# A change to a kernel

A Trainium2 kernel in raw Bass. Each change is traced through the code before it is run; then its result is given, and at the end why.

## The inputs

From the reference program:

~~~python
D_MODEL = 2048
BATCH = 1
SEQ = 256
DEPTH = 1
GRID_W = 64
CTX_LEN = 256
MIX_WIDTH = D_MODEL
DA_HEADS = 8
DA_QK_DIM = 64
DA_V_DIM = 2 * DA_QK_DIM
DA_WIDTH = DA_HEADS * DA_V_DIM
NA_HEADS = 8
NA_HEAD_DIM = 128
NA_WIDTH = NA_HEADS * NA_HEAD_DIM
NA_WIN_ROWS = 8
NA_WIN_COLS = 16
Q_BLOCK = 128
ROPE_BASE = 10000.0
NORM_EPS = 1e-6
SUBLN_EPS = 1e-5
IN_COLS = 4 * DA_WIDTH + 4 * NA_WIDTH
NA_OFF = 4 * DA_WIDTH
CHUNK = 64
D_MIX = D_MODEL
D_CONV = D_MIX // 2
D_MLSTM = D_MIX - D_CONV
CONV_K = 3
M_HEADS = 8
M_HEAD_DIM = D_MLSTM // M_HEADS
D_IN = 3 * D_CONV + 4 * D_MLSTM + 2 * M_HEADS
PEER_HEADS = 8
N_KEYS = 128
N_EXPERTS = N_KEYS * N_KEYS
PEER_TOPK = 16
PEER_QDIM = 256
PEER_HALF = PEER_QDIM // 2
PEER_BLOCK = 128
ALPHA = (2 * DEPTH) ** 0.25
BETA = (8 * DEPTH) ** -0.25
LN_EPS = 1e-5
_drawn_inputs = setup_inputs
def setup_inputs(seed=0):
    out = dict(first_inputs(seed))
    for name, value in second_inputs(seed + 1).items():
        if name != "x":
            out[name + "_2"] = value
    return out
def setup_inputs(seed=0):
    import zlib
    import numpy as np
    out = dict(_drawn_inputs(seed))
    spreads = {}
    factors = {'norm_g': 8.0,
     'b_mod': 3.572,
     'lam_q1': 8.0,
     'lam_k1': 8.0,
     'lam_q2': 3.851,
     'lam_k2': 8.0,
     'subln_g': 8.0,
     'rpb': 8.0,
     'ln_in_b_2': 4.67,
     'conv_b_2': 8.0,
     'mh_norm_g_2': 5.159,
     'ln1_b_2': 5.065,
     'ln2_b_2': 5.616}
    for name, (base, spread) in spreads.items():
        noise = np.random.default_rng([zlib.crc32(name.encode()), seed]).standard_normal(out[name].shape)
        drawn = base * np.exp(spread * noise) if base else spread * noise
        out[name] = __import__('jax').numpy.asarray(drawn.astype(out[name].dtype))
    for name, factor in factors.items():
        out[name] = (out[name] * factor).astype(out[name].dtype)
    return out
~~~

## The kernel

This version passes the check below. Parts that the changes do not touch are left out, as marked.

~~~python
import concourse.bass as bass
from concourse import mybir
from contextlib import ExitStack, contextmanager
T = 256
D = 2048
P = 128
KT = D // P
TT = T // P
WA = 1024
HEADS = 8
SLAB = 1024
LAMBDA_INIT = 0.2
MASKED = -1e30
# ... lines 14 to 20 stand in the diff
C_KEEP, C_ALL = 512, 1224
H_OFFSET = 212960
@contextmanager
def loop(eng, count, step=1):
    with eng.Fori(0, count // step) as i:
        yield i * step if step > 1 else i
def peer_block_kernel(nc, io):
    F, R = mybir.dt.float32, mybir.dt.float32r
# ... lines 29 to 32 left out
    ds = bass.ds
    ctx = ExitStack()
    def lasting_sem(name):
        return ctx.enter_context(nc.semaphore(name))
    used, to_clear = [], []
    def sem(name):
        used.append(nc.alloc_semaphore(name=name))
        return used[-1]
# ... lines 41 to 51 left out
    with ctx:
        def keep(name, shape, dt=F):
            return ctx.enter_context(nc.sbuf_tensor(name, shape, dt))
        raw = keep("raw", [P, NRAW, SLAB])
        w_hi = [keep(f"w_hi{i}", [P, SLAB], R) for i in range(2)]
        w_lo = [keep(f"w_lo{i}", [P, SLAB], R) for i in range(2)]
        raw_ready = [lasting_sem(f"raw_ready{i}") for i in range(NRAW)]
        hi_ready = lasting_sem("hi_ready")
        lo_ready = lasting_sem("lo_ready")
        multiplied = lasting_sem("multiplied")
        HALVES = [slice(0, SLAB // 2), slice(SLAB // 2, SLAB)]
        def halves(reg, m):
            return 2 * m if reg is None else reg * 2 + 2 * m
        def past(reg, n, scale=1):
            return n if reg is None else (reg if scale == 1 else reg * scale) + n
        def pairs(eng, before, body, items=2 * HEADS):
# ... lines 68 to 74 left out
        def wait_multiplied(eng, reg, n):
            eng.wait_ge(multiplied, halves(reg, n) + 4)
        passed = lasting_sem("passed")
        def raw_wait(eng, slab):
            reg, off = slab
            if reg is None:
                eng.wait_ge(raw_ready[off % NRAW], 16 * (off // NRAW + 1))
            else:
                eng.wait_ge(raw_ready[off % NRAW], reg * 4 + 16 * (off // NRAW + 1))
        def load_slabs(sp, src, base, first, last):
            def one(reg, off):
                n = base + off if reg is None else reg + (base + off)
                src_at = off if reg is None else reg + off
                if base + off >= NRAW:
                    sp.wait_ge(lo_ready, n * 2 - 2 * (NRAW - 1))
                sp.dma_start(raw[:, off % NRAW, :], src(src_at)).then_inc(raw_ready[off % NRAW], 16)
            if last - first <= NRAW:
                for off in range(first, last):
                    one(None, off)
                return
            with loop(sp, last - first, NRAW) as i:
                for s in range(NRAW):
                    one(i, first + s)
        def round_slab(act, reg, m):
            raw_wait(act, (reg, m))
            for x, half in enumerate(HALVES):
                act.wait_ge(multiplied, halves(reg, m) + (x + 1))
                act.activation(w_hi[m % 2][:, half], raw[:, m % NRAW, half], ACT.Copy).then_inc(hi_ready, 1)
        def split_slab(dve, reg, m):
            for x, half in enumerate(HALVES):
                dve.wait_ge(hi_ready, halves(reg, m) + (x + 1))
                dve.tensor_tensor(w_lo[m % 2][:, half], raw[:, m % NRAW, half], w_hi[m % 2][:, half].bitcast(F),
                                  ALU.subtract).then_inc(lo_ready, 1)
        def carry(eng):
            eng.sem_inc(passed, 1)
        def mm3(pe, out, lhs, rhs, start, stop):
            pe.matmul(out, lhs[0], rhs[0], start=start, stop=False)
            pe.matmul(out, lhs[0], rhs[1], start=False, stop=False)
            return pe.matmul(out, lhs[1], rhs[0], start=False, stop=stop)
# ... lines 114 to 133 left out
        PS = ctx.enter_context(nc.psum_tensor("PS", [P, 8, 512], F))
        cst = keep("cst", [P, C_KEEP])
        ident = cst[:, C_IDENT:C_IDENT + P]
        h_dram = nc.dram_tensor("h_dram", (P, TT, D), F, kind="Internal").ap()
        x_tok = io["x"].rearrange("(t p) d -> p t d", p=P)
        g_dram = nc.dram_tensor("g_dram", (N_KEYS * N_KEYS * T, 1), F, kind="Internal").ap()
        g_blank = g_dram.rearrange("(i n c) o -> i n (c o)", n=8, c=N_KEYS * T // 8)
        g_by_row = g_dram.rearrange("(i j t) o -> i j (t o)", j=N_KEYS, t=T)
        g_blanked = lasting_sem("g_blanked")
# ... lines 143 to 149 left out
        def chain(eng, name):
            if name not in chains:
                chains[name] = [sem(name), 0]
            def step(instruction):
                chains[name][1] += 1
                instruction.then_inc(chains[name][0], 1)
# ... lines 156 to 161 stand in the diff
        src_in2 = lambda n: io["w_in2_s"][n]
        src_out2 = lambda n: io["w_out2_s"][n]
        src_wq = lambda n: io["wq_s"][n]
        src_u = lambda n: io["u_s"][n]
        v_view = io["v"].rearrange("(i j) (a c) -> (j a) i c", j=N_KEYS, a=2)
# ... lines 167 to 173 stand in the diff
        def transpose_in(pe, src, sem_src, copied, done, banks=(0, 1)):
# ... lines 175 to 193 left out
        h_buf = nc.alloc_sbuf_tensor_at("h_buf", [P, TT, D], F, offset=H_OFFSET)
# ... lines 195 to 207 left out
        with ExitStack() as first:
            def buf(name, shape, dt=F, where=first):
                return where.enter_context(nc.sbuf_tensor(name, shape, dt))
            csta = buf("csta", [P, C_ALL - C_KEEP])
            perm = csta[:, C_PERM - C_KEEP:C_PERM - C_KEEP + P]
# ... lines 213 to 219 stand in the diff
            late = first.enter_context(ExitStack())
            x_hi = buf("x_hi", [P, KT, 2 * T], R, late)
            x_lo = buf("x_lo", [P, KT, 2 * T], R, late)
            with ExitStack() as ph:
                xs = buf("xs", [P, 4, D], F, ph)
                xT = buf("xT", [P, KT, 2 * T], F, ph)
# ... lines 226 to 249 stand in the diff
                        sp.dma_start(cin[:, :, :], io["c_cols"]).then_inc(c_in, 16)
                        load_slabs(sp, src_mod, 0, 0, NRAW)
                        load_slabs(sp, src_mod, 0, NRAW, N_MOD)
                        load_slabs(sp, src_a, base["a"], 0, NRAW)
                    @blk.gpsimd
                    def _(pool):
# ... lines 256 to 260 left out
                        with loop(pool, KT) as k:
                            pool.wait_ge(x_round, k + 1)
                            pool.tensor_tensor(x_lo[:, k, :], xT[:, k, :], x_hi[:, k, :].bitcast(F), ALU.subtract)
                    @blk.scalar
                    def _(act):
                        for t in range(4):
                            act.dma_start(xs[:, t, :], io["x" if t < 2 else "ctx"][(t % 2) * P:(t % 2 + 1) * P, :])\
# ... lines 268 to 291 stand in the diff
                        for k in range(0, KT, 2):
                            act.wait_ge(tr, k + 1)
# ... lines 294 to 338 stand in the diff
                               .then_inc(rms_asked, 1)
                        for t in range(4):
                            dve.wait_ge(rms_given, t + 1)
# ... lines 342 to 349 stand in the diff
                        step(dve.tensor_tensor(lamp[:, :, :], lamv[:, 0:4:2, :], lamv[:, 1:4:2, :], ALU.mult))
                        dve.tensor_reduce(lam[:, 0:2], lamp[:, :, :], X, ALU.add).then_inc(lam_asked, 1)
# ... lines 352 to 413 stand in the diff
                            for t in range(4):
                                if k == 0:
# ... lines 416 to 424 stand in the diff
                src = src_a if n == "a" else src_b
                acc_free, copied, permuted, perm_free = (sem(f"{x}_{n}") for x in ("acc_free", "copied", "permuted", "perm_free"))
                staged = buf(f"staged_{n}", [P, 2, T], F, ph)
                roped = buf(f"roped_{n}", [P, 2, 2, T], F, ph)
                with stage() as blk:
# ... lines 430 to 438 left out
                    def _(act):
                        act.sem_inc(acc_free, 2)
                        for part, dst, width in ((0, q_sb, T), (1, k_sb, 2 * T)):
                            m1 = m0 + 16 * part
                            with loop(act, HEADS, 2) as j:
                                for u in range(2):
# ... lines 445 to 447 left out
                                    if not rope:
                                        act.activation(dst[:, j + u, :], PS[:, u, 0:width], ACT.Copy).then_inc(acc_free, 1)
                                        continue
                                    act.wait_ge(perm_free, j + (8 * part + u + 1))
                                    if part:
                                        act.activation(dst[:, j + u, T:2 * T], PS[:, u, T:2 * T], ACT.Copy)
                                    act.activation(staged[:, u, :], PS[:, u, 0:T], ACT.Copy).then_inc(acc_free, 1)
                        for part, dst, nt in ((2, v_sb, 4), (3, g_sb, 2)):
# ... lines 456 to 462 stand in the diff
                                                       ACT.Copy if part == 2 else ACT.Silu)
                                i.then_inc(copied, 1)
                    @blk.vector
                    def _(dve):
                        if rope:
                            dve.sem_inc(perm_free, 2)
                        step = chain(dve, f"dve_{n}")
                        rotated = sem(f"rotated_{n}")
                        for part, dst in ((0, q_sb), (1, k_sb)):
                            m1 = m0 + 16 * part
                            with loop(dve, HEADS, 2) as j:
                                for s in range(4):
                                    split_slab(dve, j * 2, m1 + s + 1)
                                for u in range(2 if rope else 0):
                                    dve.wait_ge(permuted, j + (8 * part + u + 1))
                                    dve.tensor_tensor(roped[:, u, 0, :], staged[:, u, :], cos_t, ALU.mult)
                                    dve.tensor_tensor(roped[:, u, 1, :], PS[:, 2 + u, 0:T], sin_t, ALU.mult).then_inc(rotated, 1)
# ... lines 480 to 486 stand in the diff
                        for part, cols in ((0, slice(0, T)), (1, slice(0, 2 * T))):
                            m1 = m0 + 16 * part
                            with loop(pe, HEADS, 2) as j:
                                for u in range(2):
                                    pe.wait_ge(acc_free, j + (8 * part + u + 1))
# ... lines 492 to 497 left out
                        for part, nt in ((2, 4), (3, 2)):
                            for c in range(2):
                                m1 = m0 + 16 * part + 8 * c
# ... lines 501 to 509 left out
            def attend_a(q_sb, k_sb, v_sb, g_sb, ph):
# ... lines 511 to 513 left out
                at_ = buf("at_a", [P, 2, 512], F, ph)
                atT = buf("atT_a", [P, 2, 512], F, ph)
                sm = buf("sm_a", [P, 2, 12], F, ph)
                junk = buf("junk_a", [P, P], F, ph)
                ss = buf("ss", [P, 3, HEADS, TT], F, ph)
                sub_g = buf("sub_g", [P, P], F, ph)
                names = ("head_in", "scores", "mx", "nm", "exps", "recips", "recl", "p1s", "attn", "attnT", "attnT_sb",
                         "pv", "o_out", "o_squared", "sub_g_in", "weighted", "mean", "root", "root_r")
# ... lines 522 to 539 stand in the diff
                        stage_head(None, 0)
# ... lines 541 to 549 left out
                    def _(pe):
                        def score(reg, e):
# ... lines 552 to 556 left out
                            for i in range(2):
                                r = slice(64 * i, 64 * i + 64)
                                last = pe.matmul(PS[:, 2 * t + i, :], qs[r, w, t * P:(t + 1) * P], ks[r, w, :],
                                                 start=True, stop=True)
# ... lines 561 to 568 stand in the diff
                            for c in range(4):
                                last = pe.transpose(PS[:, 4 + t, c * P:(c + 1) * P], at_[:, t, c * P:(c + 1) * P], ident)
# ... lines 571 to 584 stand in the diff
                        def maxima(reg, e):
# ... lines 586 to 609 left out
                            weigh(None, 0)
# ... lines 611 to 616 stand in the diff
                        dve.wait_ge(weighted, 1)
# ... lines 618 to 626 left out
                    def _(act):
                        act.preload_act_table(ACT.Exp)
                        def exponentials(reg, e):
                            t = e % 2
                            act.wait_ge(nm, past(reg, e + 1, 2))
                            for i in range(2):
                                act.activation(pr[t][:, i, :], PS[:, 2 * t + i, :], ACT.Exp, bias=sm[:, t, 2 + i:3 + i],
                                               scale=0.125, accum_out=sm[:, t, 4 + i:5 + i]).then_inc(exps, 1)
                        def item(reg, e):
                            t = e % 2
                            act.wait_ge(attnT, past(reg, e + 1, 2))
                            act.activation(atT[:, t, :], PS[:, 4 + t, :], ACT.Copy).then_inc(attnT_sb, 1)
                            act.wait_ge(pv, past(reg, e + 1, 2))
# ... lines 640 to 648 stand in the diff
                            exponentials(None, 0)
# ... lines 650 to 655 stand in the diff
                qs = buf("qs_b", [P, 2, T], F, ph)
                sc = buf("sc_b", [P, 2, 512], F, ph)
                at_ = buf("at_b", [P, 2, 512], F, ph)
                atT = buf("atT_b", [P, 2, 512], F, ph)
                sm = buf("sm_b", [P, 2, 4], F, ph)
                names = ("head_in", "scores", "biased", "mx", "exps", "recips", "attnT", "attnT_sb", "pv", "o_out")
                head_in, scores, biased, mx, exps, recips, attnT, attnT_sb, pv, o_out = (
                    sem("b_" + x) for x in names)
                scale = float(P) ** -0.5
                with stage() as blk:
# ... lines 666 to 709 left out
                        def add_bias(reg, e):
                            t = e % 2
                            dve.wait_ge(scores, past(reg, e + 1, 2))
                            dve.scalar_tensor_tensor(sc[:, t, 0:T], PS[:, t, 0:T], scale, bias[:, t, past(reg, e // 2), :],
                                                     ALU.mult, ALU.add)
                            dve.tensor_scalar(sc[:, t, T:2 * T], PS[:, t, T:2 * T], scale, None, ALU.mult).then_inc(biased, 1)
                            dve.wait_ge(biased, past(reg, e + 1, 2))
                            dve.tensor_reduce(sm[:, t, 0:1], sc[:, t, :], X, ALU.max, negate=True).then_inc(mx, 1)
# ... lines 718 to 731 left out
                    def _(act):
# ... lines 733 to 738 left out
                        def item(reg, e):
# ... lines 740 to 745 left out
                            feats = slice(head, head + P) if reg is None else ds(reg * P + head, P)
# ... lines 747 to 754 left out
            for n in ("a", "b"):
                with ExitStack() as ph:
                    q_sb = buf(f"q_{n}", [P, HEADS, T], F, ph)
                    k_sb = buf(f"k_{n}", [P, HEADS, 2 * T], F, ph)
                    v_sb = buf(f"v_{n}", [P, 4, WA], F, ph)
                    g_sb = buf(f"g_{n}", [P, TT, WA], F, ph)
# ... lines 761 to 767 stand in the diff
                                for r2 in range(2):
                                    r = 2 * t + r2
                                    pool.dma_start(bias[64 * r2:64 * r2 + 64, t, :, :],
# ... lines 771 to 782 stand in the diff
                        if n == "a":
                            attend_a(q_sb, k_sb, v_sb, g_sb, ph2)
# ... lines 785 to 787 left out
            with ExitStack() as ph:
# ... lines 789 to 792 left out
                diag = buf("diag", [P, 2, P], F, ph)
                tmp = buf("tmp1", [P, TT, 512], F, ph)
                junk = buf("junk1", [P, D], F, ph)
                tr, rnd, cp, diag_made, gate_mm, gate_out, xin, gated, resid, squared, asked, given, prod = (
# ... lines 797 to 799 left out
                with stage() as blk:
                    @blk.sync
                    def _(sp):
                        load_slabs(sp, src_out, base["out"], NRAW, N_OUT)
                        load_slabs(sp, src_in2, base["in2"], 0, NRAW)
# ... lines 805 to 811 stand in the diff
                    @blk.tensor
                    def _(pe):
                        both = [o_a, o_b]
                        for b in range(KT // 2):
                            if b >= 2:
                                pe.wait_ge(cp, b - 1)
                            for k in range(2):
                                for t in range(TT):
                                    kk = 2 * b + k
# ... lines 821 to 861 left out
                    def _(dve):
                        step = chain(dve, "dve_out1")
                        for b in range(KT // 2):
                            dve.wait_ge(rnd, b + 1)
# ... lines 866 to 876 stand in the diff
# ... lines 877 to 909 left out
        def buf2(name, shape, dt=F, where=second):
            return where.enter_context(nc.sbuf_tensor(name, shape, dt))
# ... lines 912 to 1329 left out
        def buf3(name, shape, dt=F, where=top):
            return where.enter_context(nc.sbuf_tensor(name, shape, dt))
        GB = 2
# ... lines 1333 to 1354 left out
        with ExitStack() as ph:
# ... lines 1356 to 1391 left out
            with stage() as blk:
                @blk.sync
                def _(sp):
# ... lines 1395 to 1400 left out
                    for t in range(TT):
                        sp.wait_ge(ready, t + 1)
                        sp.dma_start(io["out"][t * P:(t + 1) * P, :], hb[:, t, :]).then_inc(out_done, 16)
                    sp.wait_ge(out_done, 32)
# ... lines 1405 to 1411 stand in the diff
                            for t in range(TT):
                                pool.indirect_dma_start(g_dram, bass.IndirectOffsetOnAxis(spot[:, t, h, k:k + 1], 0),
                                                        gt[:, t, h, k:k + 1], None, compute_op=ALU.add).then_inc(scattered, 16)
# ... lines 1415 to 1598 left out
                def _(dve):
# ... lines 1600 to 1730 left out
                    wait_multiplied(dve, None, v0 + N_V)
                    for t in range(TT):
                        for c in range(4):
                            hh = hb[:, t, c * 512:(c + 1) * 512]
                            i = dve.scalar_tensor_tensor(hh, hh, ALPHA, PS[:, 4 * t + c, :], ALU.mult, ALU.add)
                        step(i)
                        norm_stats(dve, step, hb, t, asked)
# ... lines 1738 to 1744 stand in the diff
    import numpy as np
# ... lines 1746 to 1765 left out
def feature_slabs(w):
    import numpy as np
    n = w.shape[1] // P
    return np.ascontiguousarray(w.reshape(2, 8, P, n, P).transpose(3, 0, 2, 1, 4)).reshape(2 * n, P, SLAB)
def token_slabs(w):
    import numpy as np
    n = w.shape[1] // 512
    return np.ascontiguousarray(w.reshape(8, 2, P, n, 512).transpose(3, 0, 2, 1, 4)).reshape(8 * n, P, SLAB)
def cols(v):
    return v.reshape(-1, P).T
def lay_out(i):
    import numpy as np
    w_in, w2 = i["w_in"][0], i["w_in_2"][0]
# ... lines 1779 to 1784 stand in the diff
        "c_cols": np.stack([cols(i["c"][0]), cols(i["c_ctx"])], axis=2),
# ... lines 1786 to 1792 stand in the diff
        "final_g": i["final_g"][None], "ln_in_g": i["ln_in_g_2"][None], "ln_in_b": i["ln_in_b_2"][None],
        "w_in2_s": np.concatenate([conv, feature_slabs(w2[:, 3 * WA:5 * WA]), token_slabs(w2[:, 5 * WA:7 * WA])]),
# ... lines 1795 to 1809 left out
    arrays, io = {}, {}
# ... lines 1811 to 1813 left out
        io[name] = nc.dram_tensor(f"in_{name}", a.shape, mybir.dt.from_np(a.dtype), kind="ExternalInput").ap()
# ... lines 1815 to 1818 left out
~~~

## The check

Each version is built for the chip and then run in the instruction-level simulator with its race detector on. The run must end, and the outputs must be finite and agree with the reference within bounds. A version can fail by a data race, a semaphore race, a deadlock, NaN or inf, wrong values, a read of memory that it has not written, or a refusal by the build. The simulator fills memory that was never written with NaN and refuses most reads of bytes that still belong to an earlier tile. The race detector takes semaphore waits and drains, with what follows from them, as order. Queue order serves between TensorE's matmuls and transposes, except in the row-tile case below; on another engine it does not order a compute instruction's write after an earlier compute instruction's read, whatever the distance. It also counts as data races, when nothing orders them, two engines on one PSUM bank and 32-partition quadrant, reads included; two matmuls from different row tiles of one tiling mode into one bank and quadrant; and two Pool instructions in which different Q7 cores both read or both write the same 16 partitions, the cores being counted from each operand's start partition. A wait on an engine's compute instruction covers its earlier compute instructions. Most reads of SBUF or PSUM bytes last written under another tensor's name are refused, padding included.

## Change 1, to the kernel above

~~~diff
--- before.py
+++ after.py
@@ -14,7 +14,7 @@
 ALPHA = 2 ** 0.25
 N_KEYS = 128
 TOPK = 16
-N_MOD, N_WIN_A, N_WIN_B, N_OUT, N_WIN2, N_OUT2, N_WQ, N_U, N_V = 96, 64, 64, 32, 112, 32, 32, 256, 256
+N_MOD, N_WIN_A, N_GATE, N_WIN_B, N_OUT, N_WIN2, N_OUT2, N_WQ, N_U, N_V = 64, 64, 32, 64, 32, 112, 32, 32, 256, 256
 NRAW = 4
 C_IDENT, C_ONES, C_TRI, C_IOTA = 0, 128, 256, 384
 C_PERM, C_COS, C_SIN, C_NAMASK, C_EYE8 = 512, 640, 896, 1152, 1216
@@ -156,6 +156,7 @@
                 eng.wait_ge(chains[name][0], chains[name][1])
             return step
         src_mod = lambda n: io["w_mod_s"][n]
+        src_gate = lambda n: io["w_gate_s"][n]
         src_a = lambda n: io["w_in_a"][n]
         src_b = lambda n: io["w_in_b"][n]
         src_out = lambda n: io["w_out_s"][n]
@@ -167,7 +168,7 @@
         src_v = lambda n: v_view[n]
         base = {}
         at = 0
-        for name, n in (("mod", N_MOD), ("a", N_WIN_A), ("b", N_WIN_B), ("out", N_OUT), ("in2", N_WIN2),
+        for name, n in (("mod", N_MOD), ("a", N_WIN_A), ("gate", N_GATE), ("b", N_WIN_B), ("out", N_OUT), ("in2", N_WIN2),
                         ("out2", N_OUT2), ("wq", N_WQ), ("u", N_U), ("v", N_V)):
             base[name] = at
             at += n
@@ -213,7 +214,9 @@
             cos_t = csta[:, C_COS - C_KEEP:C_COS - C_KEEP + T]
             sin_t = csta[:, C_SIN - C_KEEP:C_SIN - C_KEEP + T]
             na_mask = csta[:, C_NAMASK - C_KEEP:C_NAMASK - C_KEEP + 64]
-            modT = buf("modT", [P, 96])
+            gateT = buf("gateT", [P, KT, 2])
+            csilu = buf("csilu", [P, KT, 2])
+            bm = buf("bm", [P, 48 + KT])
             lam = buf("lam", [P, 8])
             o_a = buf("o_a", [P, TT, WA])
             o_b = buf("o_b", [P, TT, WA])
@@ -226,24 +229,16 @@
                 junk = xT[:, 4:8, :].rearrange("p a b -> p (a b)")
                 cin = buf("cin", [P, KT, 2], F, ph)
                 cex = buf("cex", [P, KT, 2], F, ph)
-                csilu = buf("csilu", [P, KT, 2], F, ph)
-                cc = xT[:, 0:4, :].rearrange("p a (b w c) -> p (a b) w c", b=4, w=2)
-                cc_hi = buf("cc_hi", [P, KT, P], R, ph)
-                cc_lo = buf("cc_lo", [P, KT, P], R, ph)
-                mod_row = buf("mod_row", [P, 2, 512], F, ph)
-                bm = buf("bm", [P, 48 + KT], F, ph)
                 lamv = buf("lamv", [P, 4, 64], F, ph)
                 lamp = buf("lamp", [P, 2, 64], F, ph)
                 ms = buf("ms", [P, 4, 4], F, ph)
-                ab = buf("ab", [P, 2, KT], F, ph)
+                mk = buf("mk", [P, KT, 2, 2], F, ph)
+                ab = buf("ab", [P, KT, 2], F, ph)
                 x_in = [sem(f"x_in{i}") for i in range(4)]
                 c_in = sem("c_in")
-                exp_c, silu_c, cc_round, cc_split, sq, rms_asked, rms_given, normed = (
-                    sem(n) for n in ("exp_c", "silu_c", "cc_round", "cc_split", "sq", "rms_asked", "rms_given", "normed"))
-                tr, tr_out, row_free, row_in, mod_tr, mod_out, lam_asked, lam_given, affine, x_round = (
-                    sem(n) for n in ("tr", "tr_out", "row_free", "row_in", "mod_tr", "mod_out", "lam_asked", "lam_given",
-                                     "affine", "x_round"))
-                tr_outv = sem("tr_outv")
+                exp_c, silu_c, sq, rms_asked, rms_given, normed, tr, tr_out, tr_outv, lam_asked, lam_given, mod_out, affine, x_round = (
+                    sem(n) for n in ("exp_c", "silu_c", "sq", "rms_asked", "rms_given", "normed", "tr", "tr_out", "tr_outv",
+                                     "lam_asked", "lam_given", "mod_out", "affine", "x_round"))
                 with stage() as blk:
                     @blk.sync
                     def _(sp):
@@ -268,24 +263,12 @@
                                .then_inc(x_in[t], 16)
                         act.wait_ge(c_in, 16)
                         act.activation(cex[:, :, :], cin[:, :, :], ACT.Exp, scale=-1.0).then_inc(exp_c, 1)
-                        act.wait_ge(silu_c, 1)
-                        act.activation(cc_hi[:, :, :], cc[:, :, :, :].rearrange("p k w c -> p k (w c)"), ACT.Copy).then_inc(cc_round, 1)
-                        round_slab(act, None, 0)
-                        def copy_row(reg, tile):
-                            wait_multiplied(act, None if reg is None else reg * 16, 8 * tile + 8)
-                            act.wait_ge(row_free, tile + 1 if reg is None else reg * 2 + (tile + 1))
-                            act.activation(mod_row[:, tile % 2, :], PS[:, 6 + tile % 2, :], ACT.Copy).then_inc(row_in, 1)
-                        act.sem_inc(row_free, 2)
-                        for u in range(2):
-                            for g in range(8):
-                                round_slab(act, None, 8 * u + g + 1)
-                                if g % 4 == 3:
-                                    t = 2 * u + g // 4
-                                    act.wait_ge(x_in[t], 16)
-                                    if t:
-                                        act.wait_ge(sq, t)
-                                    act.activation(junk[:, :], xs[:, t, :], ACT.Square, accum_out=ms[:, t, 0:1]).then_inc(sq, 1)
-                            copy_row(None, u)
+                        act.sem_inc(hi_ready, 2 * N_MOD)
+                        for t in range(4):
+                            act.wait_ge(x_in[t], 16)
+                            if t:
+                                act.wait_ge(sq, t)
+                            act.activation(junk[:, :], xs[:, t, :], ACT.Square, accum_out=ms[:, t, 0:1]).then_inc(sq, 1)
                         for t in range(4):
                             act.wait_ge(rms_asked, t + 1)
                             act.activation(ms[:, t, 2:3], ms[:, t, 1:2], ACT.Sqrt).then_inc(rms_given, 1)
@@ -294,45 +277,18 @@
                             act.activation(xT[:, k, :], PS[:, k % 4, :], ACT.Copy).then_inc(tr_out, 1)
                         act.wait_ge(lam_asked, 1)
                         act.activation(lam[:, 2:4], lam[:, 0:2], ACT.Exp).then_inc(lam_given, 1)
-                        with loop(act, 3) as q:
-                            for u in range(2):
-                                for g in range(8):
-                                    round_slab(act, q * 16, 16 + 8 * u + g + 1)
-                                copy_row(q, 2 + u)
-                        with loop(act, 2) as q:
-                            def upper(k):
-                                act.wait_ge(affine, q * 8 + (k + 1))
-                                act.activation(x_hi[:, q * 8 + k, :], xT[:, q * 8 + k, :], ACT.Copy).then_inc(x_round, 1)
-                            for u in range(2):
-                                for g in range(8):
-                                    round_slab(act, q * 16, 64 + 8 * u + g + 1)
-                                    if g % 2 and 4 * u + g // 2:
-                                        upper(4 * u + g // 2 - 1)
-                                copy_row(q, 8 + u)
-                            upper(7)
+                        for k in range(KT):
+                            if k == KT - 1:
+                                round_slab(act, None, base["a"])
+                            act.wait_ge(affine, k + 1)
+                            act.activation(x_hi[:, k, :], xT[:, k, :], ACT.Copy).then_inc(x_round, 1)
                     @blk.vector
                     def _(dve):
                         step = chain(dve, "dve0")
                         dve.wait_ge(exp_c, 1)
                         step(dve.tensor_scalar(cex[:, :, :], cex[:, :, :], 1.0, None, ALU.add))
                         step(dve.reciprocal(cex[:, :, :], cex[:, :, :]))
-                        step(dve.tensor_tensor(csilu[:, :, :], cin[:, :, :], cex[:, :, :], ALU.mult))
-                        dve.tensor_copy(cc[:, :, :, :], csilu[:, :, :, None].broadcast_to([P, KT, 2, 64])).then_inc(silu_c, 1)
-                        dve.wait_ge(cc_round, 1)
-                        dve.tensor_tensor(cc_lo[:, :, :], cc[:, :, :, :].rearrange("p k w c -> p k (w c)"),
-                                          cc_hi[:, :, :].bitcast(F), ALU.subtract).then_inc(cc_split, 1)
-                        split_slab(dve, None, 0)
-                        mt = modT[:, :].rearrange("p (a w) -> p a w", w=2)
-                        def add_bias(reg, tile):
-                            n = tile + 1 if reg is None else reg * 2 + (tile + 1)
-                            at4 = slice(4 * tile, 4 * tile + 4) if reg is None else ds(reg * 8 + 4 * tile, 4)
-                            dve.wait_ge(mod_tr, n)
-                            both = PS[:, 4 + tile % 2, :].rearrange("p (a w c) -> p a w c", a=4, w=2)[:, :, :, 0]
-                            dve.tensor_tensor(mt[:, at4, :], both, bm[:, at4][:, :, None].broadcast_to([P, 4, 2]), ALU.add)\
-                               .then_inc(mod_out, 1)
-                        for u in range(2):
-                            for g in range(8):
-                                split_slab(dve, None, 8 * u + g + 1)
+                        dve.tensor_tensor(csilu[:, :, :], cin[:, :, :], cex[:, :, :], ALU.mult).then_inc(silu_c, 1)
                         for t in range(4):
                             dve.wait_ge(sq, t + 1)
                             dve.tensor_scalar(ms[:, t, 1:2], ms[:, t, 0:1], 1.0 / D, 1e-6, ALU.mult, ALU.add)\
@@ -342,8 +298,6 @@
                             step(dve.reciprocal(ms[:, t, 3:4], ms[:, t, 2:3]))
                             dve.tensor_scalar(xs[:, t, :], xs[:, t, :], ms[:, t, 3:4], None, ALU.mult).then_inc(normed, 1)
                         dve.wait_ge(small, 64)
-                        for u in range(2):
-                            add_bias(None, u)
                         for k in range(1, KT, 2):
                             dve.wait_ge(tr, k + 1)
                             dve.tensor_copy(xT[:, k, :], PS[:, k % 4, :]).then_inc(tr_outv, 1)
@@ -352,62 +306,39 @@
                         dve.wait_ge(lam_given, 1)
                         step(dve.tensor_tensor(lam[:, 4:5], lam[:, 3:4], lam[:, 2:3], ALU.subtract))
                         dve.tensor_scalar(lam[:, 7:8], lam[:, 4:5], -LAMBDA_INIT, None, ALU.add)
-                        with loop(dve, 3) as q:
-                            for g in range(16):
-                                split_slab(dve, q * 16, 16 + g + 1)
-                            for u in range(2):
-                                add_bias(q, 2 + u)
-                        dve.wait_ge(mod_out, 8)
                         dve.wait_ge(tr_out, KT // 2)
                         dve.wait_ge(tr_outv, KT // 2)
-                        for w in range(2):
-                            i = dve.scalar_tensor_tensor(ab[:, w, :], mt[:, 16:32, w], 1.0, bm[:, 48:48 + KT],
-                                                         ALU.add, ALU.mult)
-                        step(i)
-                        with loop(dve, 2) as q:
-                            for g in range(16):
-                                split_slab(dve, q * 16, 64 + g + 1)
-                                if g % 2:
-                                    k = g // 2
-                                    kk = q * 8 + k
-                                    for w in range(2):
-                                        part = xT[:, kk, w * T:(w + 1) * T]
-                                        i = dve.tensor_scalar(part, part, ab[:, w, ds(kk, 1)], mt[:, kk, w:w + 1],
-                                                              ALU.mult, ALU.add)
-                                    i.then_inc(affine, 1)
-                            for u in range(2):
-                                add_bias(q, 8 + u)
+                        biases = bm[:, 0:2 * KT].rearrange("p (a k) -> p k a", a=2)
+                        for k in range(KT):
+                            dve.wait_ge(lo_ready, 8 * (k + 1))
+                            i = dve.tensor_tensor(mk[:, k, :, :], PS[:, 6 + k % 2, 4 * k:4 * k + 4].rearrange("p (a w) -> p a w", a=2),
+                                                  biases[:, k, :][:, :, None].broadcast_to([P, 2, 2]), ALU.add)
+                            i.then_inc(mod_out, 1)
+                            dve.wait_ge(mod_out, k + 1)
+                            step(dve.scalar_tensor_tensor(ab[:, k, :], mk[:, k, 1, :], 1.0,
+                                                          bm[:, 48 + k:49 + k].broadcast_to([P, 2]), ALU.add, ALU.mult))
+                            for w in range(2):
+                                part = xT[:, k, w * T:(w + 1) * T]
+                                i = dve.tensor_scalar(part, part, ab[:, k, w:w + 1], mk[:, k, 0, w:w + 1], ALU.mult, ALU.add)
+                            i.then_inc(affine, 1)
+                        split_slab(dve, None, base["a"])
                     @blk.tensor
                     def _(pe):
-                        pe.sem_inc(multiplied, 4)
-                        pe.wait_ge(cc_split, 1)
-                        def mod_pair(reg, pair):
-                            for u in range(2):
-                                tile = 2 * pair + u
-                                if pair:
-                                    pe.wait_ge(row_in, tile - 1 if reg is None else reg * 2 + (tile - 1))
-                                for g in range(8):
-                                    m = 8 * tile + g
-                                    for k in range(2):
-                                        pe.wait_ge(lo_ready, halves(None if reg is None else reg * 16, m) + (k + 1))
-                                        c = slice(k * 512, (k + 1) * 512)
-                                        kk = 2 * g + k
-                                        mm3(pe, PS[:, 6 + u, :], (cc_hi[:, kk, :], cc_lo[:, kk, :]),
-                                            (w_hi[m % 2][:, c], w_lo[m % 2][:, c]), kk == 0, kk == KT - 1).then_inc(multiplied, 1)
-                        def mod_transposes(reg, pair):
-                            for u in range(2):
-                                tile = 2 * pair + u
-                                pe.wait_ge(row_in, tile + 1 if reg is None else reg * 2 + (tile + 1))
-                                if pair:
-                                    pe.wait_ge(mod_out, tile - 1 if reg is None else reg * 2 + (tile - 1))
-                                for c in range(4):
-                                    last = pe.transpose(PS[:, 4 + u, c * P:(c + 1) * P], mod_row[:, u, c * P:(c + 1) * P], ident)
-                                last.then_inc(mod_tr, 1)
-                                pe.wait_ge(mod_tr, tile + 1 if reg is None else reg * 2 + (tile + 1))
-                                pe.sem_inc(row_free, 1)
-                        mod_pair(None, 0)
+                        pe.sem_inc(multiplied, 4 + 2 * N_MOD)
+                        pe.wait_ge(silu_c, 1)
+                        def shift_and_scale(k):
+                            for a in range(2):
+                                for half in range(2):
+                                    m = 4 * k + 2 * a + half
+                                    raw_wait(pe, (None, m))
+                                    for j in range(8):
+                                        last = pe.matmul(PS[:, 6 + k % 2, 4 * k + 2 * a:4 * k + 2 * a + 2], raw[:, m % NRAW, j * P:(j + 1) * P],
+                                                         csilu[:, 8 * half + j, :], start=(half == 0 and j == 0),
+                                                         stop=(half == 1 and j == 7))
+                                    last.then_inc(lo_ready, 2)
+                        for k in range(4):
+                            shift_and_scale(k)
                         pe.wait_ge(small, 64)
-                        mod_transposes(None, 0)
                         for k in range(KT):
                             if k >= 4:
                                 pe.wait_ge(tr_out if k % 2 == 0 else tr_outv, k // 2 - 1)
@@ -416,9 +347,8 @@
                                     pe.wait_ge(normed, t + 1)
                                 last = pe.transpose(PS[:, k % 4, t * P:(t + 1) * P], xs[:, t, k * P:(k + 1) * P], ident)
                             last.then_inc(tr, 1)
-                        with loop(pe, 5) as q:
-                            mod_pair(q, 1)
-                            mod_transposes(q, 1)
+                        for k in range(4, KT):
+                            shift_and_scale(k)
             def project(half_name, q_sb, k_sb, v_sb, g_sb, rope, nxt, ph, more_loads):
                 n = half_name
                 m0 = base[n]
@@ -456,7 +386,8 @@
                             for c in range(2):
                                 m1 = m0 + 16 * part + 8 * c
                                 for g in range(8):
-                                    round_slab(act, None, m1 + g + 1)
+                                    if n == "b" or m1 + g + 1 < m0 + N_WIN_A:
+                                        round_slab(act, None, m1 + g + 1)
                                 wait_multiplied(act, None, m1 + 8)
                                 for t in range(nt):
                                     i = act.activation(dst[:, t, c * 512:(c + 1) * 512], PS[:, 4 * ((c + 1) % 2) + t, :],
@@ -480,7 +411,7 @@
                                     dve.wait_ge(rotated, j + (8 * part + u + 1))
                                     dve.tensor_tensor(dst[:, j + u, 0:T], roped[:, u, 0, :], roped[:, u, 1, :], ALU.add)\
                                        .then_inc(perm_free, 1)
-                        for g in range(32):
+                        for g in range(32 if n == "b" else 31):
                             split_slab(dve, None, m0 + 32 + g + 1)
                     @blk.tensor
                     def _(pe):
@@ -522,18 +453,16 @@
                 (head_in, scores, mx, nm, exps, recips, recl, p1s, attn, attnT, attnT_sb, pv, o_out, o_squared, sub_g_in,
                  weighted, mean, root, root_r) = (
                     sem("a_" + x) for x in names)
-                blank = sem("a_blank")
+                g0 = base["gate"]
                 with stage() as blk:
                     @blk.sync
                     def _(sp):
-                        sp.wait_ge(blank, 1)
-                        sp.dma_start(g_blank, h_buf[:, :, :].rearrange("p t d -> p (t d)")[:, None, :]
-                                     .broadcast_to([P, 8, TT * D])).then_inc(g_blanked, 16)
+                        load_slabs(sp, src_gate, base["gate"], NRAW, N_GATE)
+                        load_slabs(sp, src_b, base["b"], 0, NRAW)
                     @blk.gpsimd
                     def _(pool):
                         clear_last_stage(pool)
                         pool.dma_start(sub_g[:, :], bcast(io["subln_g"])).then_inc(sub_g_in, 16)
-                        pool.memset(h_buf[:, :, :], 0.0).then_inc(blank, 1)
                         def stage_head(reg, n):
                             pool.tensor_copy(qs[:, n % 2, :], q_sb[:, past(reg, n), :])
                             pool.tensor_copy(ks[:, n % 2, :], k_sb[:, past(reg, n), :]).then_inc(head_in, 1)
@@ -561,8 +490,18 @@
                             last.then_inc(scores, 1)
                         def start():
                             pe.sem_inc(o_out, 2)
+                            pe.sem_inc(multiplied, 2 * N_GATE)
                             score(None, 0)
                             score(None, 1)
+                        def gate_slab(reg, e, half):
+                            r4 = None if reg is None else reg * 4
+                            raw_wait(pe, (r4, g0 + 2 * e + half))
+                            at = slice(2 * e, 2 * e + 2) if reg is None else ds(r4 + 2 * e, 2)
+                            for j in range(8):
+                                last = pe.matmul(PS[:, 7, at], raw[:, (2 * e + half) % NRAW, j * P:(j + 1) * P],
+                                                 csilu[:, 8 * half + j, :], start=(half == 0 and j == 0),
+                                                 stop=(half == 1 and j == 7))
+                            last.then_inc(lo_ready, 2)
                         def item(reg, e):
                             t = e % 2
                             pe.wait_ge(attn, past(reg, e + 1, 2))
@@ -571,14 +510,16 @@
                             last.then_inc(attnT, 1)
                             if reg is not None or e + 2 < 2 * HEADS:
                                 score(reg, e + 2)
+                            gate_slab(reg, e, 0)
                             pe.wait_ge(attnT_sb, past(reg, e + 1, 2))
                             pe.wait_ge(o_out, past(reg, e + 1, 2))
                             for c in range(4):
                                 head = e // 2 * P
                                 feats = slice(head, head + P) if reg is None else ds(reg * P + head, P)
-                                last = pe.matmul(PS[:, 6 + t, 0:P], atT[:, t, c * P:(c + 1) * P], v_sb[:, c, feats],
+                                last = pe.matmul(PS[:, 6, t * P:(t + 1) * P], atT[:, t, c * P:(c + 1) * P], v_sb[:, c, feats],
                                                  start=(c == 0), stop=(c == 3))
                             last.then_inc(pv, 1)
+                            gate_slab(reg, e, 1)
                         pairs(pe, start, item)
                     @blk.vector
                     def _(dve):
@@ -611,6 +552,10 @@
                         pairs(dve, start, item)
                         dve.wait_ge(o_squared, 1 + 2 * HEADS)
                         dve.wait_ge(o_out, 2 + 2 * HEADS)
+                        dve.wait_ge(lo_ready, 2 * base["b"])
+                        dve.tensor_tensor(gateT[:, :, :], PS[:, 7, 0:2 * KT].rearrange("p (k w) -> p k w", w=2),
+                                          bm[:, 32:48][:, :, None].broadcast_to([P, KT, 2]), ALU.add)
+                        split_slab(dve, None, base["b"])
                         part = (1.0 - LAMBDA_INIT) ** 2
                         dve.tensor_scalar(ss[:, 1, :, :], ss[:, 0, :, :], 1.0 / P / part, 1e-5 / part, ALU.mult, ALU.add)\
                            .then_inc(mean, 1)
@@ -640,9 +585,9 @@
                             head = e // 2 * P
                             feats = slice(head, head + P) if reg is None else ds(reg * P + head, P)
                             act.wait_ge(o_squared, past(reg, e + 1, 2))
-                            act.activation(junk[:, :], PS[:, 6 + t, 0:P], ACT.Square,
+                            act.activation(junk[:, :], PS[:, 6, t * P:(t + 1) * P], ACT.Square,
                                            accum_out=ss[:, 0, past(reg, e // 2), t:t + 1]).then_inc(o_squared, 1)
-                            act.activation(o_a[:, t, feats], PS[:, 6 + t, 0:P], ACT.Copy).then_inc(o_out, 1)
+                            act.activation(o_a[:, t, feats], PS[:, 6, t * P:(t + 1) * P], ACT.Copy).then_inc(o_out, 1)
                             if reg is not None or e + 2 < 2 * HEADS:
                                 exponentials(reg, e + 2)
                         def start():
@@ -650,6 +595,8 @@
                             exponentials(None, 1)
                             act.sem_inc(o_squared, 1)
                         pairs(act, start, item)
+                        act.sem_inc(hi_ready, 2 * N_GATE)
+                        round_slab(act, None, base["b"])
                         act.wait_ge(mean, 1)
                         act.activation(ss[:, 0, :, :], ss[:, 1, :, :], ACT.Sqrt).then_inc(root, 1)
             def attend_b(q_sb, k_sb, v_sb, g_sb, bias, ph):
@@ -761,7 +708,7 @@
                     bias = None
                     if n == "b":
                         bias = buf("bias", [P, TT, HEADS, T], F, ph)
-                        bias_in = sem("bias_in")
+                        bias_in, blank = sem("bias_in"), sem("blank")
                     def more_loads(pool):
                         if n == "b":
                             for t in range(TT):
@@ -771,12 +718,16 @@
                                                    io["rpb_e"][:, :, (7 - r) * 64:(11 - r) * 64].rearrange("h j c -> j h c"))\
                                         .then_inc(bias_in, 16)
                             pool.wait_ge(bias_in, 64)
+                            pool.memset(h_buf[:, :, :], 0.0).then_inc(blank, 1)
+                            pool.wait_ge(blank, 1)
+                            for c in range(8):
+                                pool.dma_start(g_blank[:, c, :], h_buf[:, :, :].rearrange("p t d -> p (t d)")).then_inc(g_blanked, 16)
                             m = na_mask[:, None, :].broadcast_to([P, 4, 64])
                             for t in range(TT):
                                 for h in range(HEADS):
                                     b = bias[:, t, h, :].rearrange("p (r c) -> p r c", c=64)
                                     pool.tensor_tensor(b, b, m, ALU.add)
-                    nxt = (src_b, base["b"]) if n == "a" else (src_out, base["out"])
+                    nxt = (src_gate, base["gate"]) if n == "a" else (src_out, base["out"])
                     with ExitStack() as ph2:
                         project(n, q_sb, k_sb, v_sb, g_sb, n == "a", nxt, ph2, more_loads)
                     with ExitStack() as ph2:
@@ -805,7 +756,7 @@
                     @blk.gpsimd
                     def _(pool):
                         clear_last_stage(pool)
-                        pool.wait_ge(g_blanked, 16)
+                        pool.wait_ge(g_blanked, 128)
                         pool.dma_start(h_buf[:, :, :], x_tok).then_inc(xin, 16)
                         for i, name in enumerate(("final_g", "ln_in_g", "ln_in_b")):
                             pool.dma_start(par[i][:, :], bcast(io[name])).then_inc(xin, 16)
@@ -866,11 +817,10 @@
                             s = slice(2 * b, 2 * b + 2)
                             dve.tensor_tensor(oc_lo[:, s, :], PS[:, b % 2, :].rearrange("p (k t) -> p k t", k=2),
                                               oc_hi[:, s, :].bitcast(F), ALU.subtract).then_inc(cp, 1)
-                        mt = modT[:, :].rearrange("p (a w) -> p a w", w=2)
                         for b in range(KT):
                             if b >= 2:
                                 dve.wait_ge(gate_mm, b - 1)
-                            dve.tensor_scalar(diag[:, b % 2, :], ident, mt[:, 32 + b, 0:1], None, ALU.mult).then_inc(diag_made, 1)
+                            dve.tensor_scalar(diag[:, b % 2, :], ident, gateT[:, b, 0:1], None, ALU.mult).then_inc(diag_made, 1)
                         dve.sem_inc(gated, 2)
                         dve.wait_ge(gate_out, 4)
                         dve.wait_ge(xin, 64)
@@ -1405,7 +1355,7 @@
                 @blk.gpsimd
                 def _(pool):
                     clear_last_stage(pool)
-                    pool.wait_ge(g_blanked, 16)
+                    pool.wait_ge(g_blanked, 128)
                     for h in range(HEADS):
                         pool.wait_ge(g_ready, h // GH + 1)
                         for k in range(TOPK):
@@ -1738,7 +1688,7 @@
                     for t in range(TT):
                         norm_apply(dve, step, hb, t, given, 0, par[0], par[1]).then_inc(ready, 1)
         top.close()
-NAMES = ["x", "ctx", "c_cols", "consts", "mod_cols", "lam_in", "w_mod_s", "w_in_a", "w_in_b", "rpb_e", "subln_g",
+NAMES = ["x", "ctx", "c_cols", "consts", "mod_cols", "lam_in", "w_mod_s", "w_gate_s", "w_in_a", "w_in_b", "rpb_e", "subln_g",
          "w_out_s", "final_g", "ln_in_g", "ln_in_b", "w_in2_s", "conv_cols", "w_gate_cols", "b_gate", "mh_g", "w_out2_s",
          "ln1_g", "ln1_b", "wq_s", "keys", "u_s", "v", "ln2_g", "ln2_b"]
 def constants():
@@ -1779,6 +1729,7 @@
     pad = np.pad(i["rpb"][0], ((0, 0), (0, 0), (48, 48)))
     rpb_e = np.stack([pad[:, :, 63 - j:127 - j] for j in range(64)], axis=1).reshape(HEADS, 64, 15 * 64)
     half = lambda o: np.concatenate([feature_slabs(w_in[:, o:o + 2 * WA]), token_slabs(w_in[:, o + 2 * WA:o + 4 * WA])])
+    mod = feature_slabs(i["w_mod"][0]).reshape(3, KT, 2, P, SLAB).transpose(1, 0, 2, 3, 4)
     conv = feature_slabs(w2[:, 0:3 * WA]).reshape(3, 8, 2, P, SLAB).transpose(1, 0, 2, 3, 4).reshape(48, P, SLAB)
     return {
         "x": i["x"][0], "ctx": i["ctx"][0],
@@ -1786,7 +1737,7 @@
         "consts": constants(),
         "mod_cols": np.concatenate([cols(i["b_mod"][0]), cols(i["norm_g"][0])], axis=1),
         "lam_in": np.concatenate([i["lam_q1"][0], i["lam_k1"][0], i["lam_q2"][0], i["lam_k2"][0]])[None],
-        "w_mod_s": token_slabs(i["w_mod"][0]),
+        "w_mod_s": mod[:, 0:2].reshape(N_MOD, P, SLAB), "w_gate_s": mod[:, 2].reshape(N_GATE, P, SLAB),
         "w_in_a": half(0), "w_in_b": half(4 * WA),
         "rpb_e": rpb_e, "subln_g": i["subln_g"],
         "w_out_s": token_slabs(i["w_out"][0]),
~~~

### Trace

1. Hunks in order.
- Constants and `base`: N_MOD 96 to 64, new N_GATE 32, `src_gate`. Bases become mod 0, a 64, gate 128, b 160, out 224. The total is unchanged.
- Buffers: `modT`, `cc*` and `mod_row` go. `csilu` and `bm` move to `first`, where `gateT` is new. `mk` is new and `ab` becomes [P, KT, 2]. Semaphores are trimmed.
- Stage 0 ACT: `hi_ready` += 128, four squares, unrolled `x_hi` copies, `round_slab(64)`.
- Stage 0 DVE: per-k read of PS bank `6 + k % 2` behind `lo_ready`, affine on `xT`, `split_slab(64)`.
- Stage 0 PE: `multiplied` += 132, fp32 matmuls straight from `raw` into banks 6 and 7, `lo_ready` += 2 per slab.
- `project`: half "a" skips the round and split of slab 128.
- `attend_a`: SP loads gate and b slabs. PE runs `gate_slab` into bank 7. The PV output moves from `PS[:, 6 + t, 0:P]` to `PS[:, 6, t*P:(t+1)*P]`. DVE writes `gateT`. ACT adds 64 to `hi_ready`.
- The blanking of `g_dram` moves to Pool in project "b" as 8 DMAs, and the waits become 128.
- The output stage reads `gateT`. The host lays out `w_mod_s` and `w_gate_s`.

2. Slab counters in stage 0. Slab m uses raw slot m % 4, and `raw_wait` asks for 16·(m//4 + 1). SP waits `lo_ready >= 2n - 6` before slab n: n=4 needs 2, given by PE's last matmul on slab 0. n=64 needs 122 (slab 60, same slot), and n=67 needs 128 (slab 63). MATMULs complete in program order, as the Trainium skill's "TensorE: Matmul & The Clock Gate" states, so the increment on `last` covers all eight reads.
`round_slab(64)` waits `raw_ready[0] >= 272` and `multiplied >= 129, 130`, against 132 given. `hi_ready` goes 128 to 130, which is what `split_slab(64)` waits for.
Can DVE's increments of `lo_ready` mix with PE's? `split_slab` follows the k=15 wait for 128, so they come after all of PE's.

3. Banks 6 and 7 in stage 0. DVE at k waits `lo_ready >= 8(k+1)`, the end of `shift_and_scale(k)`, and reads bank `6 + k % 2`. PE at k+2 writes the same bank, columns 4k+8 onward, and waits only on `raw_wait`.
- PE k=2, slab 8, waits on the DMA, which waits on `lo_ready >= 10`, raised by PE alone.
- DVE's read at k=0 increments `mod_out`, and the PE block contains no wait on `mod_out`. The removed `mod_transposes` held that wait; the removed `mod_pair` held `row_in`.
- PE's first four trips (k = 0..3) precede the transposes. DVE's k=0 read follows `tr`, which PE raises after those trips, so trips 0..3 are ordered before every DVE read.
- PE k=4 writes bank 6 after the transposes. Its last DVE-side wait is `tr_outv`, raised before DVE's mod loop. DVE's k=0 read of bank 6 waits on `lo_ready >= 8`, `tr_out`, `tr_outv` and `lam_given`, none of which follows PE k=4.
So PE's write at k=4 (columns 16..19) and DVE's read at k=0 (columns 0..3) share bank 6 on all four quadrants with no order in either direction. Likewise DVE k=1 (bank 7) against PE k=5, and DVE k=13 against PE k=15. The Trainium skill's "PSUM — Partial Sum Buffer" states that disjoint columns of one bank and quadrant still collide, and the check counts such pairs as data races. This is an unordered pair.

4. Accumulation flags. Each `a` group has 16 matmuls, with `start` on the first, and ends before the next group opens in that bank. A later `start` clears bits but leaves data, so the earlier columns keep their sums. Operands are SBUF fp32 [128,128] and [128,2], and the output is 2 PSUM columns; both inputs share a dtype.

5. Values. `feature_slabs` orders slabs (n, half), with n = part·16 + k. The reshape and transpose give (k, part, half), so m = 4k + 2a + half matches. Within a slab, block j holds rows (8·half + j)·128 onward, matching `csilu[:, 8*half + j, :]`. `biases[:, k, a]` is `bm[:, 16a + k]`: shift for a=0, scale for a=1, as the old `mt[:, kk]` and `mt[:, 16:32]` were. The mapping holds.

6. Other stage 0 orders. `csilu` is written by DVE and read by PE after `silu_c`. `mk` is read after `mod_out >= k+1`, and `ab` after `step`. `junk` aliases `xT[:, 4:8]`: the squares finish before `rms_asked`, hence before `normed`, `tr` and the copies into `xT`. The loader of `bm` and `small` is in omitted lines; DVE waits `small >= 64` before its first read. ACT's `round_slab(64)` at k=15 needs slab 64, which needs only PE progress, so no cycle forms.

7. Project "a". The skipped slab is m1+g+1 = 128. DVE's `range(31)` ends at 64+32+31 = 127, leaving `lo_ready` and `hi_ready` at 256. In `attend_a` the 32 gate slabs add 64, reaching 320 = 2·`base["b"]`, the value DVE waits for. `hi_ready` goes 256+64, then 322 after `round_slab(160)`. `multiplied` is 4+128+128+64 = 324, above the 322 needed. `gate_slab` waits `r4*4 + 16*(off//4 + 1)` with slot (2e+half) % 4, and 128 % 4 = 0 keeps slots aligned. The body of `pairs` is left out, so the register range is not checked.

8. PV in bank 6. PE item e waits `o_out >= e+1` with 2 preloaded, so it follows ACT's copy of item e−2 only. Item 0 writes columns 0..127 and raises `pv`; ACT then reads them with Square and Copy. PE item 1 writes columns 128..255 after `o_out >= 2`, met by the preload, and after `attnT_sb >= 2`.
Does `attnT_sb` close it? ACT raises it for item 1 with the `atT` copy, which is issued after item 0's Square and Copy, and the check states that a wait on an engine's compute instruction covers its earlier compute instructions. PE's write for item e therefore follows ACT's reads for item e−1, and ACT's reads for e follow `pv`. This pair is ordered by `pe.wait_ge(attnT_sb, ...)`. Bank 7 is written by PE only, and DVE reads it after `lo_ready >= 320`.

9. Blanking. The Pool memset is followed by `wait_ge(blank, 1)` and 8 DMAs of 16 each, giving 128, which both later waits use. `h_buf` sits at offset 212960; whether it overlaps buffers live during project "b" cannot be formed, since allocations are left out. `gateT` is written in `attend_a` and read stages later.

10. Weighing. The counts, layouts and the new PV placement close. Step 3 remains open: PE's `shift_and_scale(4)` onward writes banks 6 and 7 while DVE reads earlier columns of the same banks, with no wait from PE on `mod_out`. The missing order is independent of schedule and lies in the first stage, ahead of the unknown `h_buf` overlap. The run is expected to stop with a PSUM bank data race.

Verdict before the run: it fails with a data race (chance of passing: 6 in 100).

### Result

The version failed with a data race.

~~~text
PsumBankConflict: PSUM bank conflict (core 0): DVE READ(PS) and the earlier PE WRITE(PS) both use PSUM bank 6, partitions 0-31, and nothing orders them: the earlier instruction is PE instruction #211 and engine DVE is only synchronized with PE instructions through #192.
Prior Instruction I-657 :  PE Matmult out=[dt.float32@PS_set+3090:[[4096, 128], [1, 2]]] in=[dt.float32@csilu_set+4:[[32, 128], [1, 2]], dt.float32@raw_set+2304:[[4096, 128], [1, 128]]] start_tensor_calc=False stop_tensor_calc=False tile_size=(128, 128) tile_position=(0, 0) 
Current Instruction I-292 : DVE TensorTensor wait:S[lo_ready]>=8 out=[dt.float32@mk_set:[[64, 128], [1, 4]]] in=[dt.float32@PS_set+3072:[[4096, 128], [1, 4]], dt.float32@bm_set:[[64, 128], [16, 2], [0, 2]]] op=AluOpType.add  update:S[mod_out]++1
~~~

## Trying a fix

Step 3 found it. DVE I-292 (`lo_ready>=8`, `PS_set+3072`) is the k=0 read. PE I-657, #211, writes column 18 of bank 6: k=4, a=1, j=2, nineteen past #192. Trips 4 to 15 each need `mod_out >= k - 1`; trips 0 to 3 must stay unguarded.

~~~diff
--- before.py
+++ after.py
@@ -349,4 +349,5 @@
                             last.then_inc(tr, 1)
                         for k in range(4, KT):
+                            pe.wait_ge(mod_out, k - 1)
                             shift_and_scale(k)
             def project(half_name, q_sb, k_sb, v_sb, g_sb, rope, nxt, ph, more_loads):
~~~

Before PE writes at trip k, DVE has read every earlier column group of that bank: trip 4 waits for 3 reads, trip 15 for 14. No cycle forms, since those reads need `lo_ready` of at most 8(k-1), raised by trips 0 to k-2. The attention stage's counts and its bank 6 order close. The remaining risk is the space under `h_buf` in project "b", whose allocations are partly left out, and any fault hidden behind the first. Chance of passing: 84 in 100.

The patched version passed the check.

The pass confirms that the added wait on `mod_out` orders the pair of the message, with no deadlock or second fault; the patched version was not run on a chip. It cures the fault. Its price is that PE's trip k can no longer start before DVE's read of trip k−2 is done, and so cannot overlap the DVE work before that read either. "trips 0 to 3 must stay unguarded" is too wide: for trip 1, `k - 1` is 0, so of trips 1 to 3 only trips 2 and 3 would deadlock. The forecast's "counts ... close" leaned on left-out `pairs`.

## Why change 1 failed

The rule comes from the check and from the Trainium skill, "PSUM — Partial Sum Buffer": two engines on one bank and quadrant collide even on disjoint columns. Before the change, PE's waits on `mod_out` in `mod_transposes` and on `row_in` in `mod_pair` guarded its banks.

By that page a chip is harmed whenever the two accesses overlap in time: `PSUM_COLLISION`, status 1004, and mostly wrong read data.

The trace in hindsight. Step 3 decided it: it found no PE wait on `mod_out`, excluded trips 0..3 through `tr`, and named PE k=4 against DVE k=0 on bank 6, columns 16..19, the pair in the message.

Step 6 rested on the omitted loader of `bm`, step 7 on the omitted `pairs` and `project` increments, step 9 on omitted allocations. The patched version leaves all of these as the change wrote them and passes, so no fault that the check can see came from them. It also keeps the PV output in bank 6, which bears out step 8's order through `attnT_sb` under the race detector.

To carry over. When a change lets TensorE write successive results into a PSUM bank that another engine drains, check that waits, direct or through other engines, order each write and each read of the same bank and quadrant one way or the other. Trips 0 to 3 need no wait on the reader, because every read comes after them. Separate columns in one bank and quadrant give no protection.
